# A change to a kernel

A Trainium2 kernel in Tile. Each change is traced through the code before it is run; then its result is given, and at the end why.

## The inputs

From the reference program:

~~~python
D_MODEL = 1024
BATCH = 1
SEQ = 1024
DEPTH = 1
CHUNK = 64
N_BRANCH = 3
BRANCH_WIDTH = D_MODEL // 2
POOL_WINDOWS = (2, 4, 8, 16)
N_POOL_GROUPS = len(POOL_WINDOWS)
POOL_GROUP = BRANCH_WIDTH // N_POOL_GROUPS
CONV_K = 3
SB_HEAD_DIM = 64
SB_HEADS = BRANCH_WIDTH // SB_HEAD_DIM
Q_BLOCK = 128
RMS_EPS = 1e-6
IN_SIZES = (BRANCH_WIDTH,) * 10 + (N_BRANCH * D_MODEL,)
N_IN = sum(IN_SIZES)
kernel_name = "hybrid_pool_conv_stickbreak_block"
_drawn_inputs = setup_inputs
def setup_inputs(seed: int = 0) -> dict:
    key = jax.random.key(seed)
    ks = jax.random.split(key, 10)
    f32 = jnp.float32
    x = jax.random.normal(ks[0], (BATCH, SEQ, D_MODEL), f32)
    pre_norm_g = 1.0 + 0.05 * jax.random.normal(ks[1], (DEPTH, D_MODEL), f32)
    w_in = jax.random.normal(ks[2], (DEPTH, D_MODEL, N_IN), f32) * D_MODEL ** -0.5
    pool_w = jax.random.normal(ks[3], (DEPTH, N_POOL_GROUPS, POOL_GROUP, POOL_GROUP), f32) * POOL_GROUP ** -0.5
    pool_scale = 1.0 + 0.1 * jax.random.normal(ks[4], (DEPTH, BRANCH_WIDTH), f32)
    conv_w = jax.random.normal(ks[5], (DEPTH, CONV_K, BRANCH_WIDTH), f32) * CONV_K ** -0.5
    conv_b = 0.01 * jax.random.normal(ks[6], (DEPTH, BRANCH_WIDTH), f32)
    w_branch = jax.random.normal(ks[7], (DEPTH, N_BRANCH, BRANCH_WIDTH, D_MODEL), f32) * BRANCH_WIDTH ** -0.5
    w_out = jax.random.normal(ks[8], (DEPTH, D_MODEL, D_MODEL), f32) * D_MODEL ** -0.5
    post_norm_g = 1.0 + 0.05 * jax.random.normal(ks[9], (DEPTH, D_MODEL), f32)
    return {"x": x, "pre_norm_g": pre_norm_g, "w_in": w_in, "pool_w": pool_w,
            "pool_scale": pool_scale, "conv_w": conv_w, "conv_b": conv_b,
            "w_branch": w_branch, "w_out": w_out, "post_norm_g": post_norm_g}
def setup_inputs(seed=0):
    import zlib
    import numpy as np
    out = dict(_drawn_inputs(seed))
    spreads = {}
    factors = {'conv_b': 8.0}
    for name, (base, spread) in spreads.items():
        noise = np.random.default_rng([zlib.crc32(name.encode()), seed]).standard_normal(out[name].shape)
        drawn = base * np.exp(spread * noise) if base else spread * noise
        out[name] = __import__('jax').numpy.asarray(drawn.astype(out[name].dtype))
    for name, factor in factors.items():
        out[name] = (out[name] * factor).astype(out[name].dtype)
    return out
~~~

## The kernel

This version passes the check below.

~~~python
from contextlib import ExitStack
import concourse.bass as bass
import concourse.tile as tile
from concourse import mybir
from concourse.masks import make_identity
from concourse._compat import with_exitstack
F32 = mybir.dt.float32
F32R = mybir.dt.float32r
AF = mybir.ActivationFunctionType
ALU = mybir.AluOpType
PSUM = bass.MemoryType.PSUM
P = 128
D = 1024
S = 1024
KB = D // P
HALF = 512
BW = 512
NB = BW // P
EPS = 1e-6
MASKED = -2.0 ** 60
WINDOWS = (2, 4, 8, 16)
PAD = 16
(POOL_V, POOL_G, CONV_X, CONV_GB, CONV_GC, CONV_G, SB_Q, SB_K, SB_V, SB_G, MERGE) = (4 * i for i in range(11))
HALVES = (slice(0, HALF), slice(HALF, S))
TOP, BOT = slice(0, 64), slice(64, P)
def f32(ap):
    return ap.bitcast(F32)
@with_exitstack
def hybrid_block_kernel(ctx, tc, x, g_pre, w_in, pool_w, pool_scale, conv_w, conv_b, w_branch, w_out, g_post, out):
    nc = tc.nc
    op = lambda name, bufs, **kw: ctx.enter_context(tc.tile_pool(name=name, bufs=bufs, **kw))
    const = op("const", 1)
    ps_g = op("ps_g", 3, space=PSUM)
    wraw = op("wraw", 3, side="right")
    wsp = op("wsp", 3)
    bigp = op("big", KB)
    def h_tiles(name):
        return [[bigp.tile([P, 4, HALF], F32R, tag="big", name=f"{name}{kh}_{t}") for t in range(2)] for kh in range(2)]
    hh, hl = h_tiles("hh"), h_tiles("hl")
    def block_halves(blocks):
        return [w_in[b, kh] for b in blocks for kh in range(2)]
    order = []
    for blocks in ([SB_K, SB_V], [SB_V + 1, SB_K + 1, SB_Q + 1], [SB_V + 2, SB_K + 2, SB_Q + 2],
                   [SB_G, SB_V + 3, SB_K + 3, SB_Q + 3], [SB_G + 1, SB_G + 2, SB_G + 3]):
        order += block_halves(blocks)
    ready = []
    def split(raw, hi, lo, eng):
        nc.scalar.copy(hi, raw)
        eng.tensor_tensor(out=lo, in0=raw, in1=f32(hi), op=ALU.subtract)
    def weight(raw, eng):
        hi = wsp.tile([P, HALF], F32R, tag="hi", name="w_hi")
        lo = wsp.tile([P, HALF], F32R, tag="lo", name="w_lo")
        split(raw, hi, lo, eng)
        return hi, lo
    def loaded(src, eng):
        raw = wraw.tile([P, HALF], F32, tag="raw", name="w_raw")
        nc.sync.dma_start(raw, src)
        return weight(raw, eng)
    def stationary():
        for n, src in enumerate(order):
            yield loaded(src, nc.vector if n < 4 else nc.gpsimd)
        first = plan[0][1]
        for kh in range(2):
            yield loaded(w_in[first[0], kh], nc.gpsimd)
        for d in range(KB):
            yield loaded(w_branch[2 * KB + d], nc.vector)
        for what, n in plan:
            if what == "branch":
                yield loaded(w_branch[n], nc.gpsimd)
            else:
                yield from pair_parts(n, n is first)
    source = stationary()
    def next_w(ahead=2):
        while len(ready) < 1 + ahead:
            got = next(source, None)
            if got is None:
                break
            ready.append(got)
        return ready.pop(0)
    plan = [("pair", (POOL_G + g, POOL_V + g)) for g in range(NB)]
    for c in range(NB):
        plan += [("pair", (CONV_X + c, CONV_GC + c)), ("pair", (CONV_GB + c, CONV_G + c))]
    for b in (2, 0, 1):
        for d in range(0, KB, 2):
            plan.append(("pair", (MERGE + b * KB + d, MERGE + b * KB + d + 1)))
            if b == 0 or b == 1 and d < 4:
                plan += [("branch", b * KB + d), ("branch", b * KB + d + 1)]
    plan += [("branch", KB + d) for d in range(4, KB)]
    held = {}
    def pair_parts(pair, first):
        a = {}
        for key, n, kh in (("11", pair[0], 0), ("21", pair[1], 0), ("22", pair[1], 1), ("12", pair[0], 1)):
            a[key] = held["raw"].tile([P, HALF], F32, tag="raw", name="s_raw")
            nc.sync.dma_start(a[key], w_in[n, kh])
        def total(a, b, how):
            o = held["sum"].tile([P, HALF], F32, tag="s", name="s")
            nc.vector.tensor_tensor(out=o, in0=a, in1=b, op=how)
            return o
        if not first:
            yield weight(a["11"], nc.gpsimd)
        s1 = total(a["21"], a["22"], ALU.add)
        s2 = total(s1, a["11"], ALU.subtract)
        yield weight(s2, nc.vector if first else nc.gpsimd)
        if not first:
            yield weight(a["12"], nc.gpsimd)
        yield weight(total(a["11"], a["21"], ALU.subtract), nc.gpsimd)
        yield weight(s1, nc.gpsimd)
        yield weight(a["22"], nc.gpsimd)
        yield weight(total(a["12"], s2, ALU.subtract), nc.gpsimd)
    expo = const.tile([P, 4], F32, name="expo")
    nc.gpsimd.memset(expo, -0.5)
    warm = const.tile([P, 1], F32, name="warm")
    nc.scalar.activation(warm, expo[:, 0:1], AF.Sigmoid)
    ident = const.tile([P, P], F32, name="ident")
    make_identity(nc, ident)
    ones = const.tile([P, 1], F32, name="ones")
    nc.gpsimd.memset(ones, 1.0)
    zeros = const.tile([P, 1], mybir.dt.bfloat16, name="zeros")
    ident_r = const.tile([P, P], F32R, name="ident_r")
    mask_r = const.tile([P, P], F32R, name="mask_r")
    pscale_sb = const.tile([P, NB], F32, name="pscale_sb")
    convw_sb = const.tile([P, NB, 3], F32, name="convw_sb")
    convb_sb = const.tile([P, NB], F32, name="convb_sb")
    rcnt = const.tile([P, 4, PAD], F32, name="rcnt")
    cnt = const.tile([P, PAD], F32, name="cnt")
    def load_small():
        nc.vector.memset(zeros, 0.0)
        nc.scalar.copy(ident_r, ident)
        future = wraw.tile([P, HALF], F32, tag="raw", name="future")[:, 0:P]
        nc.vector.memset(future, 0.0)
        nc.gpsimd.affine_select(out=future, in_=future, pattern=[[-1, P]], compare_op=ALU.is_gt, fill=MASKED, base=0,
                                channel_multiplier=1)
        nc.scalar.copy(mask_r, future)
        nc.sync.dma_start(pscale_sb, pool_scale)
        nc.sync.dma_start(convw_sb, conv_w)
        nc.sync.dma_start(convb_sb, conv_b)
        for t in range(PAD):
            nc.gpsimd.memset(cnt[:, t:t + 1], float(t + 1))
        for gi, w in enumerate(WINDOWS):
            nc.vector.tensor_scalar(out=rcnt[:, gi, :], in0=cnt, scalar1=float(w), scalar2=None, op0=ALU.min)
            nc.vector.reciprocal(out=rcnt[:, gi, :], in_=rcnt[:, gi, :])
    def half_block(ps, ws, t):
        n = 0
        for k in range(KB):
            hi, lo = ws[k // 4]
            a = slice(k % 4 * P, (k % 4 + 1) * P)
            for l, r in ((hi, hh), (hi, hl), (lo, hh)):
                nc.tensor.matmul(ps, l[:, a], r[k // 4][t][:, k % 4, :], start=(n == 0), stop=(n == 3 * KB - 1))
                n += 1
            yield k
    def block(post):
        ws = [next_w(), next_w()]
        for t in range(2):
            ps = ps_g.tile([P, HALF], F32, tag="g", name="g_ps")
            for k in half_block(ps, ws, t):
                if k == KB - 1:
                    post(t, ps)
                yield
    def run(gen):
        for _ in gen:
            pass
    def evict(o, ps, t):
        if t == 0:
            nc.scalar.copy(o, ps)
        else:
            nc.vector.tensor_copy(o, ps)
    def copy_into(o):
        return lambda t, ps: evict(o[:, HALVES[t]], ps, t)
    y_sb = []
    ysb_stack = ExitStack()
    ysb_pool = ysb_stack.enter_context(tc.tile_pool(name="ysb", bufs=4, side="right"))
    qk_stack = ExitStack()
    qkp = qk_stack.enter_context(tc.tile_pool(name="qk", bufs=3))
    def tmp_tile():
        return qkp.tile([P, S], F32, tag="tmp", name="tmp", bufs=2)
    ops = {}
    def part(tag, name, **kw):
        return qkp.tile([P, S], F32R, tag=tag, name=name, **kw)
    def sub(o, a, b):
        nc.vector.tensor_tensor(out=o, in0=a, in1=f32(b), op=ALU.subtract)
    def k_parts(p):
        def post(t, ps):
            ts = HALVES[t]
            if t == 0:
                ops["k", p] = [(part("k", "khi"), part("kl", "klo", bufs=3)) for _ in range(2)]
            for side, other, (hi, lo) in zip((TOP, BOT), (BOT, TOP), ops["k", p]):
                nc.scalar.copy(hi[side, ts], ps[side, :])
                sub(lo[side, ts], ps[side, :], hi[side, ts])
                nc.scalar.copy(hi[other, ts], ps[side, :])
                nc.scalar.copy(lo[other, ts], f32(lo[side, ts]))
        return post
    def q_parts(p):
        def post(t, ps):
            ts = HALVES[t]
            if t == 0:
                ops["q", p] = [part("q", "qa"), part("q", "qb")]
            for side, other, q in zip((TOP, BOT), (BOT, TOP), ops["q", p]):
                nc.scalar.copy(q[side, ts], ps[side, :])
                sub(q[other, ts], ps[side, :], q[side, ts])
        return post
    with tc.tile_pool(name="xp", bufs=1) as xp, tc.tile_pool(name="ps_s", bufs=2, space=PSUM) as ps_s:
        g_bc = xp.tile([P, D], F32, tag="g", name="g_bc")
        nc.scalar.dma_start(g_bc, g_pre.broadcast_to([P, D]))
        xns = []
        def normed(i):
            xt = xp.tile([P, D], F32, tag="xt", name="xt", bufs=8)
            nc.sync.dma_start(xt, x[i * P:(i + 1) * P, :])
            junk = xp.tile([P, D], F32, tag="junk", name="junk")
            ssq = xp.tile([P, 1], F32, tag="ssq", name="ssq", bufs=4)
            nc.scalar.activation(junk, xt, AF.Square, accum_out=ssq)
            var = xp.tile([P, 1], F32, tag="var", name="var", bufs=4)
            nc.vector.tensor_scalar(out=var, in0=ssq, scalar1=1.0 / D, scalar2=EPS, op0=ALU.mult, op1=ALU.add)
            r = xp.tile([P, 1], F32, tag="rstd", name="rstd", bufs=4)
            nc.gpsimd.tensor_tensor(out=r, in0=var, in1=expo[:, 0:1], op=ALU.pow)
            nc.vector.scalar_tensor_tensor(out=xt, in0=xt, scalar=r, in1=g_bc, op0=ALU.mult, op1=ALU.mult)
            xns.append(xt)
        def transposed(i):
            ts = slice(i % 4 * P, (i % 4 + 1) * P)
            for kh in range(2):
                tp = ps_s.tile([P, 4, P], F32, tag="xtp", name="xtp", bufs=4)
                for j in range(4):
                    k = 4 * kh + j
                    nc.tensor.transpose(tp[:, j, :], xns[i][:, k * P:(k + 1) * P], ident)
                hi, lo = hh[kh][i // 4][:, :, ts], hl[kh][i // 4][:, :, ts]
                nc.scalar.copy(hi, tp)
                nc.vector.tensor_tensor(out=lo, in0=tp, in1=f32(hi), op=ALU.subtract)
        for i in range(4):
            normed(i)
        first_w = [next_w(0), next_w(0)]
        for i in range(4):
            transposed(i)
        for i in range(4, 8):
            normed(i)
        q_w = qkp.tile([P, 2, S], F32R, tag="vc", name="q_w", bufs=1)
        second_w = []
        for kh, ks in enumerate(HALVES):
            raw = wraw.tile([P, HALF], F32, tag="raw", name="w_raw")
            nc.sync.dma_start(raw, w_in[SB_Q, kh])
            split(raw, q_w[:, 0, ks], q_w[:, 1, ks], nc.gpsimd)
            second_w.append((q_w[:, 0, ks], q_w[:, 1, ks]))
        blocks = list(zip((first_w, second_w), (k_parts(0), q_parts(0))))
        for t in range(2):
            for ws, post in blocks:
                ps = ps_g.tile([P, HALF], F32, tag="g", name="g_ps")
                run(half_block(ps, ws, t))
                if t == 0 and post is blocks[0][1]:
                    for i in range(4, 8):
                        transposed(i)
                post(t, ps)
    load_small()
    def silu_block(s):
        def post(t, ps):
            nc.scalar.activation(s[:, HALVES[t]], ps, AF.Sigmoid)
            nc.vector.tensor_tensor(out=s[:, HALVES[t]], in0=ps, in1=s[:, HALVES[t]], op=ALU.mult)
        return block(post)
    with tc.tile_pool(name="wt", bufs=3) as wtp, \
            tc.tile_pool(name="au", bufs=3) as au, tc.tile_pool(name="ps_z", bufs=2, space=PSUM) as ps_z, \
            tc.tile_pool(name="ps_w", bufs=2, space=PSUM) as ps_w, \
            tc.tile_pool(name="ps_o", bufs=1, space=PSUM) as ps_o:
        def k_block(p):
            yield from block(k_parts(p))
        def q_block(p):
            yield from block(q_parts(p))
        def v_block(p):
            t = tmp_tile()
            yield from block(copy_into(t))
            ops["vt", p] = t
            if p == 0:
                v_split(0)
        def v_split(p):
            t = ops["vt", p]
            vc = qkp.tile([P, KB, 2, P], F32R, tag="vc", name="vc", bufs=1)
            for b in range(2):
                tp = ps_w.tile([P, 4, 2, 64], F32, tag="tp", name="tp")
                for j in range(4):
                    tok = (4 * b + j) * P
                    nc.tensor.transpose(tp[:, j].rearrange("p a b -> p (a b)"), t[:, tok:tok + P], ident)
                js = slice(4 * b, 4 * b + 4)
                for s in range(2):
                    h_at, l_at = (TOP, BOT) if s == 0 else (BOT, TOP)
                    nc.scalar.copy(vc[:, js, s, h_at], tp[:, :, s, :])
                    sub(vc[:, js, s, l_at], tp[:, :, s, :], vc[:, js, s, h_at])
            ops["v", p] = vc
        def g_block(p):
            s = tmp_tile()
            yield from silu_block(s)
            ops["g", p] = s
            if p < 3:
                nc.gpsimd.tensor_tensor(out=y_sb[p], in0=y_sb[p], in1=s, op=ALU.mult)
        def fillers(p):
            gens = ([v_block(0), v_block(1), k_block(1), q_block(1)], [v_block(2), k_block(2), q_block(2)],
                    [g_block(0), v_block(3), k_block(3), q_block(3)], [g_block(1), g_block(2), g_block(3)])[p]
            for g in gens:
                yield from g
        def logits(p, s, i):
            n = (i + 1) * P
            q = ops["q", p][s]
            k, kl = ops["k", p][s]
            qs = slice(i * P, n)
            sp = au.tile([P, S], F32, tag="sp", name="sp", bufs=4)
            sn = au.tile([P, S], F32, tag="sn", name="sn", bufs=2)
            mid = (i + 1) // 2 * P if n > HALF else 0
            for c0, c1 in ((mid, n), (0, mid)):
                if c0 == c1:
                    continue
                w = c1 - c0
                z = ps_z.tile([P, HALF], F32, tag="z", name="z")
                nc.tensor.matmul(z[:, :w], q[:, qs], k[:, c0:c1], start=True, stop=False)
                if c1 == n:
                    nc.tensor.matmul(z[:, w - P:w], ident_r, mask_r, start=False, stop=False)
                nc.tensor.matmul(z[:, :w], q[:, qs], kl[:, c0:c1], start=False, stop=True)
                nc.scalar.activation(sn[:, c0:c1], z[:, :w], AF.Sigmoid, scale=-0.125)
                nc.scalar.activation(sp[:, c0:c1], z[:, :w], AF.Sigmoid, scale=0.125)
            rev = sn[:, 0:n][:, ::-1]
            nc.vector.tensor_tensor_scan(out=rev, data0=rev, data1=zeros.to_broadcast([P, n]), initial=1.0, op0=ALU.mult,
                                         op1=ALU.max)
            nc.gpsimd.tensor_tensor(out=sp[:, 0:n - 1], in0=sp[:, 0:n - 1], in1=sn[:, 1:n], op=ALU.mult)
            ops["w", p, s, i] = sp
        def transposes(p, s, i):
            sp = ops.pop(("w", p, s, i))
            key = ("wt", p, s, i // 2)
            wh, wl = ops.setdefault(key, ([], []))
            qsub = slice((i % 2) * P, (i % 2) * P + P)
            for c, j0 in enumerate(range(0, i + 1, 4)):
                j1 = min(i + 1, j0 + 4)
                m = j1 - j0
                if c >= len(wh):
                    wh.append(wtp.tile([P, 4, 2 * P], F32R, tag="wh", name="wh"))
                    wl.append(wtp.tile([P, 4, 2 * P], F32R, tag="wl", name="wl"))
                tp = ps_w.tile([P, 4, P], F32, tag="tp", name="tp")
                for j in range(j0, j1):
                    nc.tensor.transpose(tp[:, j - j0, :], sp[:, j * P:(j + 1) * P], ident)
                nc.scalar.copy(wh[c][:, 0:m, qsub], tp[:, 0:m, :])
                sub(wl[c][:, 0:m, qsub], tp[:, 0:m, :], wh[c][:, 0:m, qsub])
        def values(p, s, i):
            wh, wl = ops.pop(("wt", p, s, i // 2))
            vc = ops["v", p]
            rows, other = (BOT, TOP) if s else (TOP, BOT)
            if len(y_sb) <= p:
                y_sb.append(ysb_pool.tile([P, S], F32, tag="ysb", name="ysb"))
            o = ps_o.tile([P, 2 * P], F32, tag="o", name="o")
            for j in range(i + 1):
                cs = slice(0, 2 * P) if j < i else slice(P, 2 * P)
                for wt in (wl, wh):
                    nc.tensor.matmul(o[:, cs], vc[:, j, s, :], wt[j // 4][:, j % 4, cs],
                                     start=(j == 0 and wt is wl), stop=(j == i and wt is wh))
            low = au.tile([P, 2 * P], F32, tag="low", name="low", bufs=2)
            nc.scalar.copy(low[rows, :], o[other, :])
            nc.vector.tensor_tensor(out=y_sb[p][rows, (i - 1) * P:(i + 1) * P], in0=o[rows, :], in1=low[rows, :], op=ALU.add)
        steps = [(p, s, i) for p in range(4) for s in range(2) for i in range(KB)]
        LAG = 3
        AHEAD = 6
        fill = None
        for n in range(len(steps) + LAG + 1):
            if n < len(steps):
                p, s, i = steps[n]
                at = 8 * s + i
                if at == 0:
                    if fill is not None:
                        run(fill)
                    fill = fillers(p)
                    total = (64, 48, 64, 48)[p]
                    used = AHEAD
                    for _ in range(AHEAD):
                        next(fill, None)
                logits(p, s, i)
            else:
                at = 15
            if p == 3:
                done = total * (8 * s + i + 1 + max(0, n - len(steps) + 1)) // (16 + LAG)
            else:
                done = total * (at + 1) // 16
            quota = max(0, done - used)
            used += quota
            for _ in range(quota // 2):
                next(fill, None)
            if 0 <= n - LAG < len(steps):
                transposes(*steps[n - LAG])
            for _ in range(quota - quota // 2):
                next(fill, None)
            m = n - LAG - 1
            if m >= 0 and steps[m][2] % 2 == 1:
                values(*steps[m])
                if steps[m][1:] == (1, KB - 1) and steps[m][0] < 3:
                    v_split(steps[m][0] + 1)
        run(fill)
        for ts in HALVES:
            nc.vector.tensor_tensor(out=y_sb[3][:, ts], in0=y_sb[3][:, ts], in1=ops["g", 3][:, ts], op=ALU.mult)
    qk_stack.close()
    def pool_of(name, bufs, **kw):
        stack = ExitStack()
        return stack.enter_context(tc.tile_pool(name=name, bufs=bufs, reuse_waits="tile", **kw)), stack.close
    dram = op("dram", 1, space=bass.MemoryType.DRAM)
    def kept(name, n):
        return [dram.tile([P, S], F32, tag=f"{name}{i}", name=f"{name}{i}") for i in range(n)]
    proj_d, gp_d, gc_d, yp_d, yc_d = kept("proj", KB), kept("gp", KB), kept("gc", KB), kept("yp", NB), kept("yc", NB)
    def split_y(y, pool):
        hi = pool.tile([P, S], F32R, tag="yhi", name="yhi")
        lo = pool.tile([P, S], F32R, tag="ylo", name="ylo")
        split(y, hi, lo, nc.vector)
        return hi, lo
    def branch_proj(ys, weights, post, banks):
        whi, wlo = weights
        for t in range(2):
            pp = banks.tile([P, HALF], F32, tag="pp", name="pp")
            n = 0
            for k in range(NB):
                a = slice(k * P, (k + 1) * P)
                yh, yl = ys[k]
                for l, r in ((wlo, yh), (whi, yl), (whi, yh)):
                    nc.tensor.matmul(pp, l[:, a], r[:, HALVES[t]], start=(n == 0), stop=(n == 3 * NB - 1))
                    n += 1
            post(HALVES[t], pp)
    ps_p = op("ps_p", 3, space=PSUM)
    tpool = op("quarters", 6, reuse_waits="tile")
    (b11, b12), (b21, b22) = [[(hh[kh][t], hl[kh][t]) for t in range(2)] for kh in range(2)]
    def quarter(name):
        return tuple(tpool.tile([P, 4, HALF], F32R, tag="t", name=f"{name}{x}") for x in "hl")
    t1, t2, t3 = quarter("t1"), quarter("t2"), quarter("t3")
    t4 = b12
    ysp, close_ysp = pool_of("ysp", 4)
    stp, close_stp = pool_of("stp", 2)
    def build_quarters(j):
        def temp():
            return stp.tile([P, HALF], F32, tag="q", name="q", bufs=6)
        def whole(b):
            o = temp()
            nc.vector.tensor_tensor(out=o, in0=f32(b[0][:, j, :]), in1=f32(b[1][:, j, :]), op=ALU.add)
            return o
        def minus(a, b, q):
            o = temp()
            nc.vector.tensor_tensor(out=o, in0=a, in1=b, op=ALU.subtract)
            split(o, q[0][:, j, :], q[1][:, j, :], nc.vector)
            return o
        f12, f22 = whole(b12), whole(b22)
        d1 = minus(f12, whole(b11), t1)
        d2 = minus(f22, d1, t2)
        minus(f22, f12, t3)
        minus(whole(b21), d2, t4)
    def product(b):
        hi, lo = next_w()
        at_g = turn[0] % 5 < 3
        bank = ps_g.tile([P, HALF], F32, tag="g", name="g_ps") if at_g else held["q"].tile([P, HALF], F32, tag="q", name="q_ps")
        turn[0] += 1
        n = 0
        for j in range(4):
            a = slice(j * P, (j + 1) * P)
            for l, r in ((hi, b[0]), (hi, b[1]), (lo, b[0])):
                nc.tensor.matmul(bank, l[:, a], r[:, j, :], start=(n == 0), stop=(n == 11))
                n += 1
        return bank
    turn = [0]
    early = []
    early += [product(b11), product(b21)]
    y_parts = [split_y(y, ysp) for y in y_sb]
    ysb_stack.close()
    held["raw"] = op("sraw", 5, side="right", reuse_waits="tile")
    held["sum"] = op("ssum", 3, side="right", reuse_waits="tile")
    for d in range(KB):
        o = stp.tile([P, S], F32, tag="o", name="proj")
        branch_proj(y_parts, next_w(), lambda ts, pp: nc.scalar.copy(o[:, ts], pp), ps_p)
        nc.sync.dma_start(proj_d[d], o)
        if d % 2 == 0:
            build_quarters(d // 2)
    close_stp()
    close_ysp()
    gpool = op("gates", 4, side="right", reuse_waits="tile")
    tmps = op("tmps", 1, side="right", reuse_waits="tile")
    held["q"] = op("ps_q", 2, space=PSUM, reuse_waits="tile")
    def run_pair(fin0, fin1, mid=None):
        m1, u2, u3 = [tmps.tile([P, HALF], F32, tag=t, name=t) for t in ("m1", "u2", "u3")]
        p1, p2 = early or (product(b11), None)
        nc.scalar.copy(m1, p1)
        if p2 is not None:
            fin0(0, p2, m1)
            early.clear()
        added(u2, product(t2), m1)
        if p2 is None:
            fin0(0, product(b21), m1)
        added(u3, product(t3), u2)
        m5 = product(t1)
        added(u2, m5, u2)
        fin1(1, m5, u3)
        fin1(0, product(t4), u3)
        if mid is not None:
            mid()
        fin0(1, product(b22), u2)
    def added(o, ps, add):
        nc.vector.tensor_tensor(out=o, in0=ps, in1=add, op=ALU.add)
    def copy_fin(o):
        return lambda t, ps, add: added(o[:, HALVES[t]], ps, add)
    def gate_fin(g):
        def fin(t, ps, add):
            o = g[:, HALVES[t]]
            added(o, ps, add)
            nc.scalar.activation(o, o, AF.Sigmoid)
        return fin
    def summed(ps, add):
        u = gpool.tile([P, HALF], F32, tag="pr", name="u", bufs=2)
        added(u, ps, add)
        return u
    def silu_fin(s):
        def fin(t, ps, add):
            u = summed(ps, add)
            nc.scalar.activation(s[:, HALVES[t]], u, AF.Sigmoid)
            nc.vector.tensor_tensor(out=s[:, HALVES[t]], in0=u, in1=s[:, HALVES[t]], op=ALU.mult)
        return fin
    def times_fin(o):
        def fin(t, ps, add):
            u = summed(ps, add)
            nc.vector.tensor_tensor(out=o[:, HALVES[t]], in0=u, in1=o[:, HALVES[t]], op=ALU.mult)
        return fin
    def padded(pool, tag, bufs=1):
        return pool.tile([P, PAD + S], F32, tag=tag, name=tag, bufs=bufs)
    def conv_branch(pool, mid):
        for c in range(NB):
            xc = padded(pool, "pb2")[:, PAD:]
            z = padded(pool, "pb0")
            nc.vector.memset(z[:, 0:PAD], 0.0)
            run_pair(copy_fin(xc), copy_fin(z[:, PAD:]), mid if c == 0 else None)
            nc.vector.tensor_tensor(out=z[:, PAD:], in0=z[:, PAD:], in1=xc, op=ALU.mult)
            acc = padded(pool, "pb1")[:, PAD:]
            nc.vector.tensor_scalar(out=acc, in0=z[:, PAD - 2:PAD - 2 + S], scalar1=convw_sb[:, c, 0:1],
                                    scalar2=convb_sb[:, c:c + 1], op0=ALU.mult, op1=ALU.add)
            for j in (1, 2):
                nc.vector.scalar_tensor_tensor(out=acc, in0=z[:, PAD - 2 + j:PAD - 2 + j + S], scalar=convw_sb[:, c, j:j + 1],
                                               in1=acc, op0=ALU.mult, op1=ALU.add)
            s = gpool.tile([P, S], F32, tag="g", name="sig")
            run_pair(times_fin(acc), silu_fin(s))
            nc.vector.tensor_tensor(out=s, in0=acc, in1=s, op=ALU.mult)
            nc.sync.dma_start(yc_d[c], s)
    def pool_branch(pool):
        raw = wraw.tile([P, HALF], F32, tag="raw", name="pw")
        pw_hi = pool.tile([P, HALF], F32R, tag="pwh", name="pwh", bufs=1)
        pw_lo = pool.tile([P, HALF], F32R, tag="pwl", name="pwl", bufs=1)
        nc.sync.dma_start(raw, pool_w)
        split(raw, pw_hi, pw_lo, nc.vector)
        def mix(gi, s, ph, pl):
            a = slice(gi * P, (gi + 1) * P)
            for t in range(2):
                mx = ps_p.tile([P, HALF], F32, tag="pp", name="mx")
                for n, (l, r) in enumerate(((pw_lo, ph), (pw_hi, pl), (pw_hi, ph))):
                    nc.tensor.matmul(mx, l[:, a], r[:, HALVES[t]], start=(n == 0), stop=(n == 2))
                nc.vector.scalar_tensor_tensor(out=s[:, HALVES[t]], in0=mx, scalar=pscale_sb[:, gi:gi + 1],
                                               in1=s[:, HALVES[t]], op0=ALU.mult, op1=ALU.mult)
            nc.sync.dma_start(yp_d[gi], s)
        last = None
        for gi, w in enumerate(WINDOWS):
            v, nxt, spare = padded(pool, "v", 2), padded(pool, "pb1"), padded(pool, "pb2")
            cur = v
            for b_ in (v, nxt, spare):
                nc.vector.memset(b_[:, 0:PAD], 0.0)
            s = gpool.tile([P, S], F32, tag="g", name="sig")
            run_pair(silu_fin(s), copy_fin(v[:, PAD:]), last)
            sh = 1
            while sh < w:
                nc.vector.tensor_tensor(out=nxt[:, PAD:], in0=cur[:, PAD:], in1=cur[:, PAD - sh:PAD + S - sh], op=ALU.add)
                cur, nxt, spare = nxt, spare, nxt
                sh *= 2
            hd = pool.tile([P, PAD], F32, tag="phd", name="phd", bufs=1)
            nc.vector.tensor_tensor(out=hd, in0=cur[:, PAD:2 * PAD], in1=rcnt[:, gi, :], op=ALU.mult)
            nc.vector.scalar_tensor_tensor(out=nxt[:, PAD:], in0=cur[:, PAD:], scalar=1.0 / w, in1=v[:, PAD:],
                                           op0=ALU.mult, op1=ALU.subtract)
            nc.vector.tensor_tensor(out=nxt[:, PAD:2 * PAD], in0=hd, in1=v[:, PAD:2 * PAD], op=ALU.subtract)
            ph = gpool.tile([P, S], F32R, tag="g", name="ph")
            pl = gpool.tile([P, S], F32R, tag="g", name="pl")
            split(nxt[:, PAD:], ph, pl, nc.vector)
            last = lambda gi=gi, s=s, ph=ph, pl=pl: mix(gi, s, ph, pl)
        return last
    def gate_pair():
        gs = [gpool.tile([P, S], F32, tag="g", name="g") for _ in range(2)]
        run_pair(gate_fin(gs[0]), gate_fin(gs[1]))
        return gs
    def part_of(src, ts):
        o = gpool.tile([P, HALF], F32, tag="pr", name="pr", bufs=2)
        nc.sync.dma_start(o, src[:, ts])
        return o
    def parts_in_dram(d):
        return [part_of(proj_d[d], ts) for ts in HALVES]
    work, close_work = pool_of("work", 2)
    conv_branch(work, pool_branch(work))
    close_work()
    for d in range(0, KB, 2):
        prs = parts_in_dram(d)
        for i, g in enumerate(gate_pair()):
            for ts, pr in zip(HALVES, prs if i == 0 else parts_in_dram(d + 1)):
                nc.vector.tensor_tensor(out=g[:, ts], in0=g[:, ts], in1=pr, op=ALU.mult)
            nc.sync.dma_start(proj_d[d + i], g)
    ypp, close_ypp = pool_of("ypp", 4)
    def y_parts_of(srcs):
        parts = []
        for src in srcs:
            hi = ypp.tile([P, S], F32R, tag="yhi", name="yhi")
            lo = ypp.tile([P, S], F32R, tag="ylo", name="ylo")
            for ts in HALVES:
                split(part_of(src, ts), hi[:, ts], lo[:, ts], nc.vector)
            parts.append((hi, lo))
        return parts
    def merged(ys, d, g, prs, take):
        def post(ts, pp):
            nc.vector.tensor_tensor(out=g[:, ts], in0=pp, in1=g[:, ts], op=ALU.mult)
            nc.gpsimd.tensor_tensor(out=g[:, ts], in0=prs[0 if ts is HALVES[0] else 1], in1=g[:, ts], op=ALU.add)
            if take is not None:
                take(d, ts, g[:, ts])
        branch_proj(ys, next_w(), post, ps_p)
        if take is None:
            nc.sync.dma_start(proj_d[d], g)
    def gated(ys, pairs=KB // 2):
        for d in range(0, 2 * pairs, 2):
            prs = parts_in_dram(d)
            for i, g in enumerate(gate_pair()):
                merged(ys, d + i, g, prs if i == 0 else parts_in_dram(d + 1), None)
    m_parts = {}
    def take_merged(d, ts, m):
        if d not in m_parts:
            o = tpool.tile([P, 2, S], F32R, tag="t", name="m") if d < 4 else bigp.tile([P, 2, S], F32R, tag="big", name="m")
            m_parts[d] = (o[:, 0, :], o[:, 1, :])
        split(m, m_parts[d][0][:, ts], m_parts[d][1][:, ts], nc.vector)
    def out_weight(o, d, es):
        raw = wraw.tile([P, HALF], F32, tag="raw", name="wo_raw")
        nc.sync.dma_start(raw, w_out[d, :, es])
        split(raw, o[:, 0, :], o[:, 1, :], nc.gpsimd)
        return o[:, 0, :], o[:, 1, :]
    wo = ([], [])
    def taken_back():
        back = tpool.tile([P, 2, S], F32, tag="t", name="back")
        for d in range(KB):
            if d < 4:
                m = back[:, d % 2, :]
                nc.sync.dma_start(m, proj_d[d])
                take_merged(d, slice(0, S), m)
            if d % 2 == 0:
                o = bigp.tile([P, 4, HALF], F32R, tag="big", name="oh")
            wo[0].append(out_weight(o[:, d % 2 * 2:d % 2 * 2 + 2, :], d, HALVES[0]))
            yield d
    coming_back = taken_back()
    waiting = []
    def take(*merged_half):
        waiting.append(merged_half)
        if len(waiting) > 1:
            take_merged(*waiting.pop(0))
        next(coming_back, None)
    gated(y_parts_of(yp_d))
    y_conv = y_parts_of(yc_d)
    gated(y_conv, 2)
    gs = gate_pair() + gate_pair()
    next(coming_back)
    for d in range(4, KB):
        merged(y_conv, d, gs[d - 4], parts_in_dram(d), take)
    take_merged(*waiting.pop(0))
    for _ in coming_back:
        pass
    close_ypp()
    wo1p = op("wo1", KB, reuse_waits="tile")
    fin = op("fin", 1, reuse_waits="tile")
    late = tpool.tile([P, 2, S], F32, tag="t", name="late")
    gpost_sb, junk = late[:, 0, :], late[:, 1, 0:HALF]
    nc.sync.dma_start(gpost_sb, g_post.broadcast_to([P, D]))
    for d in range(KB):
        wo[1].append(out_weight(wo1p.tile([P, 2, HALF], F32R, tag="wo", name="wo"), d, HALVES[1]))
    def out_products(i, ps, ds, h, es):
        a = slice(i * P, (i + 1) * P)
        for d in ds:
            (mh, ml), (oh, ol) = m_parts[d], wo[h][d]
            for n, (l, r) in enumerate(((ml, oh), (mh, ol), (mh, oh))):
                nc.tensor.matmul(ps, l[:, a], r[:, es], start=(d == 0 and n == 0), stop=(d == KB - 1 and n == 2))
    turn = [0]
    def out_bank():
        turn[0] += 1
        return (ps_g.tile([P, HALF], F32, tag="g", name="o_ps") if turn[0] % 2
                else ps_p.tile([P, HALF], F32, tag="pp", name="o_ps"))
    def square(ps, var):
        ssq = fin.tile([P, 1], F32, tag="ssq", name="ssq", bufs=4)
        nc.scalar.activation(junk[:, 0:ps.shape[-1]], ps, AF.Square, accum_out=ssq)
        o = fin.tile([P, 1], F32, tag="var", name="var", bufs=S // P + 4)
        if var is None:
            nc.vector.tensor_scalar(out=o, in0=ssq, scalar1=1.0 / D, scalar2=EPS, op0=ALU.mult, op1=ALU.add)
        else:
            nc.vector.scalar_tensor_tensor(out=o, in0=ssq, scalar=1.0 / D, in1=var, op0=ALU.mult, op1=ALU.add)
        return o
    def scaled(ps, o, es):
        nc.vector.tensor_tensor(out=o, in0=ps, in1=gpost_sb[:, es], op=ALU.mult)
    kept_o, kept_var = [], []
    def first_half(i, ps):
        kept_var.append(square(ps, None))
        o = (held["raw"].tile([P, HALF], F32, tag="raw", name="o0") if i < 5
             else held["sum"].tile([P, HALF], F32, tag="s", name="o0"))
        scaled(ps, o, HALVES[0])
        kept_o.append(o)
    n_tok = S // P
    ahead = [ps_g.tile([P, HALF], F32, tag="g", name="o_ps") for _ in range(3)]
    for ds in (range(KB - 1), range(KB - 1, KB)):
        for i in range(3):
            out_products(i, ahead[i], ds, 0, slice(0, HALF))
    for i in range(n_tok):
        if i < 3:
            ps = ahead[i]
        else:
            ps = out_bank()
            out_products(i, ps, range(KB), 0, slice(0, HALF))
        first_half(i, ps)
    for i in range(n_tok):
        a = slice(i * P, (i + 1) * P)
        xr = gpool.tile([P, D], F32, tag="g", name="xr")
        nc.sync.dma_start(xr, x[a, :])
        o1 = gpool.tile([P, HALF], F32, tag="pr", name="o1", bufs=2)
        var = kept_var[i]
        pieces = (slice(0, HALF),) if i < n_tok - 1 else (slice(0, 256), slice(256, HALF))
        for es in pieces:
            ps = out_bank()[:, 0:es.stop - es.start]
            out_products(i, ps, range(KB), 1, es)
            var = square(ps, var)
            scaled(ps, o1[:, es], slice(HALF + es.start, HALF + es.stop))
        r = fin.tile([P, 1], F32, tag="rstd", name="rstd", bufs=2)
        nc.gpsimd.tensor_tensor(out=r, in0=var, in1=expo[:, 0:1], op=ALU.pow)
        for o, es in [(kept_o[i], HALVES[0])] + [(o1[:, es], slice(HALF + es.start, HALF + es.stop)) for es in pieces]:
            nc.vector.scalar_tensor_tensor(out=o, in0=o, scalar=r, in1=xr[:, es], op0=ALU.mult, op1=ALU.add)
            nc.sync.dma_start(out[a, es], o)
_INS = ["x", "pre_norm_g", "w_in", "pool_w", "pool_scale", "conv_w", "conv_b", "w_branch", "w_out", "post_norm_g"]
_OUTS = [((S, D), "float32")]
def kernel(**inputs):
    import numpy as _np
    import concourse.bacc as _bacc
    import concourse.tile as _tile
    from concourse import mybir as _mybir
    from concourse.bass_utils import run_bass_kernel_spmd as _run
    x = _np.asarray(inputs["x"]).reshape(S, D)
    v = {"x": x}
    v.update((name, _np.asarray(inputs[name])) for name in _INS[1:])
    rows = lambda a, n: a.reshape(n, P).T
    v["pre_norm_g"] = v["pre_norm_g"].reshape(1, D)
    nb = v["w_in"].shape[-1] // P
    v["w_in"] = v["w_in"].reshape(2, 4, P, nb, P).transpose(3, 0, 2, 1, 4).reshape(nb, 2, P, HALF)
    v["pool_w"] = v["pool_w"].reshape(NB, P, P).transpose(1, 0, 2).reshape(P, HALF)
    v["pool_scale"] = rows(v["pool_scale"], NB)
    v["conv_w"] = v["conv_w"].reshape(3, NB, P).transpose(2, 1, 0)
    v["conv_b"] = rows(v["conv_b"], NB)
    v["w_branch"] = v["w_branch"].reshape(3, NB, P, KB, P).transpose(0, 3, 2, 1, 4).reshape(3 * KB, P, HALF)
    v["w_out"] = v["w_out"].reshape(KB, P, D)
    v["post_norm_g"] = v["post_norm_g"].reshape(1, D)
    nc = _bacc.Bacc("TRN2", target_bir_lowering=False, num_devices=1)
    arrays, args = {}, []
    for name in v:
        a = _np.ascontiguousarray(v[name])
        arrays[f"in_{name}_dram"] = a
        args.append(nc.dram_tensor(f"in_{name}_dram", a.shape, _mybir.dt.from_np(a.dtype), kind="ExternalInput").ap())
    for i, (shape, dtype) in enumerate(_OUTS):
        dt = _mybir.dt.from_np(_np.dtype(dtype))
        args.append(nc.dram_tensor(f"out_{i}_dram", shape, dt, kind="ExternalOutput").ap())
    with _tile.TileContext(nc) as tc:
        hybrid_block_kernel(tc, *args)
    r = _run(nc, [arrays], core_ids=[0])
    return _np.asarray(r.results[0]["out_0_dram"]).reshape(1, S, D)
~~~

## The check

Each version is built for the chip and then run in the instruction-level simulator with its race detector on. The run must end, and the outputs must be finite and agree with the reference within bounds. A version can fail by a data race, a semaphore race, a deadlock, NaN or inf, wrong values, a read of memory that it has not written, or a refusal by the build. The simulator fills memory that was never written with NaN and refuses most reads of bytes that still belong to an earlier tile. Tile gives a tile its slot at its first write; tiles of one tag take their slots in the order in which the code first writes them, while other ready work may be reordered; a deadlock over slots is found when the kernel is built. The race detector takes semaphore waits and drains, with what follows from them, as order. Queue order serves between TensorE's matmuls and transposes, except in the row-tile case below; on another engine it does not order a compute instruction's write after an earlier compute instruction's read, whatever the distance. It also counts as data races, when nothing orders them, two engines on one PSUM bank and 32-partition quadrant, reads included; two matmuls from different row tiles of one tiling mode into one bank and quadrant; and two Pool instructions in which different Q7 cores both read or both write the same 16 partitions, the cores being counted from each operand's start partition. A wait on an engine's compute instruction covers its earlier compute instructions. Most reads of SBUF or PSUM bytes last written under another tensor's name are refused, padding included.

## Change 1, to the kernel above

~~~diff
--- before.py
+++ after.py
@@ -58,7 +58,7 @@
         return weight(raw, eng)
     def stationary():
         for n, src in enumerate(order):
-            yield loaded(src, nc.vector if n < 4 else nc.gpsimd)
+            yield loaded(src, nc.vector if 2 <= n < 4 else nc.gpsimd)
         first = plan[0][1]
         for kh in range(2):
             yield loaded(w_in[first[0], kh], nc.gpsimd)
@@ -139,13 +139,13 @@
         for gi, w in enumerate(WINDOWS):
             nc.vector.tensor_scalar(out=rcnt[:, gi, :], in0=cnt, scalar1=float(w), scalar2=None, op0=ALU.min)
             nc.vector.reciprocal(out=rcnt[:, gi, :], in_=rcnt[:, gi, :])
-    def half_block(ps, ws, t):
+    def half_block(ps, ws, t, cols=slice(0, HALF)):
         n = 0
         for k in range(KB):
             hi, lo = ws[k // 4]
             a = slice(k % 4 * P, (k % 4 + 1) * P)
             for l, r in ((hi, hh), (hi, hl), (lo, hh)):
-                nc.tensor.matmul(ps, l[:, a], r[k // 4][t][:, k % 4, :], start=(n == 0), stop=(n == 3 * KB - 1))
+                nc.tensor.matmul(ps[:, cols], l[:, a], r[k // 4][t][:, k % 4, cols], start=(n == 0), stop=(n == 3 * KB - 1))
                 n += 1
             yield k
     def block(post):
@@ -200,11 +200,12 @@
         return post
     with tc.tile_pool(name="xp", bufs=1) as xp, tc.tile_pool(name="ps_s", bufs=2, space=PSUM) as ps_s:
         g_bc = xp.tile([P, D], F32, tag="g", name="g_bc")
-        nc.scalar.dma_start(g_bc, g_pre.broadcast_to([P, D]))
         xns = []
         def normed(i):
             xt = xp.tile([P, D], F32, tag="xt", name="xt", bufs=8)
             nc.sync.dma_start(xt, x[i * P:(i + 1) * P, :])
+            if i == 1:
+                nc.sync.dma_start(g_bc, g_pre.broadcast_to([P, D]))
             junk = xp.tile([P, D], F32, tag="junk", name="junk")
             ssq = xp.tile([P, 1], F32, tag="ssq", name="ssq", bufs=4)
             nc.scalar.activation(junk, xt, AF.Square, accum_out=ssq)
@@ -224,29 +225,38 @@
                 hi, lo = hh[kh][i // 4][:, :, ts], hl[kh][i // 4][:, :, ts]
                 nc.scalar.copy(hi, tp)
                 nc.vector.tensor_tensor(out=lo, in0=tp, in1=f32(hi), op=ALU.subtract)
-        for i in range(4):
-            normed(i)
+        def q_weights():
+            for kh, ks in enumerate(HALVES):
+                raw = wraw.tile([P, HALF], F32, tag="raw", name="w_raw")
+                nc.sync.dma_start(raw, w_in[SB_Q, kh])
+                split(raw, q_w[:, 0, ks], q_w[:, 1, ks], nc.gpsimd)
+                yield q_w[:, 0, ks], q_w[:, 1, ks]
+        normed(0)
+        normed(1)
         first_w = [next_w(0), next_w(0)]
-        for i in range(4):
-            transposed(i)
+        transposed(0)
+        normed(2)
+        q_w = qkp.tile([P, 2, S], F32R, tag="vc", name="q_w", bufs=1)
+        second_w = list(q_weights())
+        transposed(1)
+        normed(3)
+        k_post, q_post = k_parts(0), q_parts(0)
+        k_ps, q_ps = [ps_g.tile([P, HALF], F32, tag="g", name="g_ps") for _ in range(2)]
+        run(half_block(k_ps, first_w, 0, slice(0, 256)))
+        transposed(2)
+        run(half_block(q_ps, second_w, 0, slice(0, 256)))
+        transposed(3)
         for i in range(4, 8):
             normed(i)
-        q_w = qkp.tile([P, 2, S], F32R, tag="vc", name="q_w", bufs=1)
-        second_w = []
-        for kh, ks in enumerate(HALVES):
-            raw = wraw.tile([P, HALF], F32, tag="raw", name="w_raw")
-            nc.sync.dma_start(raw, w_in[SB_Q, kh])
-            split(raw, q_w[:, 0, ks], q_w[:, 1, ks], nc.gpsimd)
-            second_w.append((q_w[:, 0, ks], q_w[:, 1, ks]))
-        blocks = list(zip((first_w, second_w), (k_parts(0), q_parts(0))))
-        for t in range(2):
-            for ws, post in blocks:
-                ps = ps_g.tile([P, HALF], F32, tag="g", name="g_ps")
-                run(half_block(ps, ws, t))
-                if t == 0 and post is blocks[0][1]:
-                    for i in range(4, 8):
-                        transposed(i)
-                post(t, ps)
+        for i, (ps, ws, post) in enumerate(((k_ps, first_w, k_post), (q_ps, second_w, q_post))):
+            for n in half_block(ps, ws, 0, slice(256, HALF)):
+                if i == 1 and n % 2 == 1:
+                    transposed(4 + n // 2)
+            post(0, ps)
+        for ws, post in ((first_w, k_post), (second_w, q_post)):
+            ps = ps_g.tile([P, HALF], F32, tag="g", name="g_ps")
+            run(half_block(ps, ws, 1))
+            post(1, ps)
     load_small()
     def silu_block(s):
         def post(t, ps):
@@ -592,14 +602,16 @@
         for src in srcs:
             hi = ypp.tile([P, S], F32R, tag="yhi", name="yhi")
             lo = ypp.tile([P, S], F32R, tag="ylo", name="ylo")
-            for ts in HALVES:
-                split(part_of(src, ts), hi[:, ts], lo[:, ts], nc.vector)
+            y = gpool.tile([P, S], F32, tag="g", name="y")
+            nc.sync.dma_start(y, src)
+            split(y, hi, lo, nc.vector)
             parts.append((hi, lo))
         return parts
     def merged(ys, d, g, prs, take):
         def post(ts, pp):
             nc.vector.tensor_tensor(out=g[:, ts], in0=pp, in1=g[:, ts], op=ALU.mult)
-            nc.gpsimd.tensor_tensor(out=g[:, ts], in0=prs[0 if ts is HALVES[0] else 1], in1=g[:, ts], op=ALU.add)
+            adder = nc.gpsimd if take is None else nc.vector
+            adder.tensor_tensor(out=g[:, ts], in0=prs[0 if ts is HALVES[0] else 1], in1=g[:, ts], op=ALU.add)
             if take is not None:
                 take(d, ts, g[:, ts])
         branch_proj(ys, next_w(), post, ps_p)
@@ -656,8 +668,6 @@
     late = tpool.tile([P, 2, S], F32, tag="t", name="late")
     gpost_sb, junk = late[:, 0, :], late[:, 1, 0:HALF]
     nc.sync.dma_start(gpost_sb, g_post.broadcast_to([P, D]))
-    for d in range(KB):
-        wo[1].append(out_weight(wo1p.tile([P, 2, HALF], F32R, tag="wo", name="wo"), d, HALVES[1]))
     def out_products(i, ps, ds, h, es):
         a = slice(i * P, (i + 1) * P)
         for d in ds:
@@ -667,7 +677,7 @@
     turn = [0]
     def out_bank():
         turn[0] += 1
-        return (ps_g.tile([P, HALF], F32, tag="g", name="o_ps") if turn[0] % 2
+        return (ps_g.tile([P, HALF], F32, tag="g", name="o_ps") if turn[0] > 3 and turn[0] % 2 == 0
                 else ps_p.tile([P, HALF], F32, tag="pp", name="o_ps"))
     def square(ps, var):
         ssq = fin.tile([P, 1], F32, tag="ssq", name="ssq", bufs=4)
@@ -699,6 +709,7 @@
             ps = out_bank()
             out_products(i, ps, range(KB), 0, slice(0, HALF))
         first_half(i, ps)
+        wo[1].append(out_weight(wo1p.tile([P, 2, HALF], F32R, tag="wo", name="wo"), i, HALVES[1]))
     for i in range(n_tok):
         a = slice(i * P, (i + 1) * P)
         xr = gpool.tile([P, D], F32, tag="g", name="xr")
~~~

### Trace

1. The hunks in order.
   - `stationary`: the low parts of weights n = 0 and 1 move from Vector to Pool (tags "raw", "hi", "lo").
   - `half_block`: gains `cols`, slicing `ps` and the moving operand.
   - `xp` prologue: the `g_bc` load leaves its place before `normed` and goes inside `normed`, under `if i == 1`, on the sync queue.
   - Prologue body: the order of `normed`, `transposed`, `next_w`, `q_w` and the products changes; `k_ps` and `q_ps` are built in two column halves.
   - `y_parts_of`: one [P, S] tile of tag "g" replaces two "pr" parts.
   - `merged`: the add goes to Vector when `take` is set.
   - Tail: the `wo[1]` loads move into the first token loop, and `out_bank` picks its banks differently.

2. `stationary`. Does `2 <= n < 4` give Pool an illegal operand? For n = 0 and 1 `split` issues `nc.scalar.copy(hi, raw)` and then `nc.gpsimd.tensor_tensor(out=lo, in0=raw, in1=f32(hi))`. All three are SBUF tiles starting at partition 0, so each Q7 core stays on its own 16 partitions. The Pool limit on PSUM is not touched. Legal.

3. `half_block` with `cols`. `k_ps` takes 24 matmuls into columns 0:256 with start at n = 0 and stop at n = 23. Later `slice(256, HALF)` issues another start in the same bank. By the Trainium skill's PSUM page, a first matmul clears the written bits of the whole bank but no data. The question is whether a sum is still open in 0:256. It is not: `run(half_block(k_ps, first_w, 0, slice(0, 256)))` has issued all 24 before the second group begins, and TensorE writes land in issue order. `q_ps` is a separate tile and so a separate bank. The sums survive.

4. Columns read by those products. The first halves read `hh[kh][0][:, k % 4, 0:256]` and the same of `hl`. `transposed(0)` writes 0:128 and `transposed(1)` writes 128:256, both called earlier. The second halves read 256:512, written by `transposed(2)` and `transposed(3)`, also earlier. Every byte has a writer.

5. The t = 1 columns. In the q pass, n runs 0..7, and odd n calls `transposed(4 + n // 2)`: n = 1 gives 4, n = 3 gives 5, n = 5 gives 6, n = 7 gives 7. `normed(4)` to `normed(7)` have run by then, so `xns[7]` exists. These put transposes between q matmuls, but into "xtp" banks, four of them beside three of "g": seven of eight. The t = 1 blocks follow with all columns written. No fault.

6. The `g_bc` move. Who writes `g_bc` before its first read? The allocation `g_bc = xp.tile([P, D], F32, tag="g", name="g_bc")` writes nothing. The old next line loaded it; that line is deleted. The only remaining writer is `nc.sync.dma_start(g_bc, g_pre.broadcast_to([P, D]))` under `if i == 1`.
   First trip, i = 0: `normed(0)` loads `xt`, skips the condition, runs Square with `accum_out=ssq`, forms `var`, forms `r`, and issues `nc.vector.scalar_tensor_tensor(out=xt, in0=xt, scalar=r, in1=g_bc, ...)`. That statement lies between two hunks and is unchanged, so it is part of `normed`.
   Second trip, i = 1: only here is the load issued, and then the second multiply reads it.

7. Could scheduling put the load ahead of the first read? Dependencies are recorded as instructions are traced. At the trace of trip 0, `g_bc` has no writer, so the read has no producer to wait on. The later DMA writes bytes that an earlier traced instruction reads, which makes it a write after a read: it must wait for the multiply of trip 0. The edge therefore runs the wrong way. No call order rescues it, since `normed(0)` precedes `normed(1)` in the new body and no other statement touches `g_bc`. A slot is also given only at the first write, which is after this read. So the first token tile is scaled by memory that was never written.

8. `q_w` and the raw ring. `next_w(0)` twice takes raw allocations 0 and 1; `q_weights` takes 2 and 3. The fourth waits for the first to be released by its copy and subtraction, both traced already. `q_w` is allocated before `list(q_weights())` runs, so the closure finds it, and each half of it is written by `split`. Later `vc` in `v_split` follows the last q matmul under one slot. This closes.

9. The post calls. `k_post` and `q_post` create their operand tiles at t = 0 and fill 0:512, then 512:1024 at t = 1. For both, `post(0, ps)` comes after the second column group. Full columns are read.

10. `y_parts_of`. `y` is [P, S] of tag "g", one of four slots, filled whole by `nc.sync.dma_start(y, src)` before `split`. Earlier users of that ring have their last reads traced already. `merged` on Vector: `prs[...]` and `g` are both SBUF at partition 0. Neither gives a fault.

11. The tail. `wo[1]` is appended for i = 0..7 in the first loop, and n_tok = KB = 8, so all eight exist before `out_products(i, ps, range(KB), 1, es)`. In the first loop `out_bank` is called five times with turns 1 to 5: "pp", "pp", "pp", "g", "pp". The fourth "pp" needs the first one's release, which `first_half(3, ps)` supplies earlier in the text. The "g" request needs `ahead[0]`, released by `first_half(0, ...)`. The rings turn over.

12. Weighing. The column split, the interleaved transposes, the "g" ring and the bank choice all close on printed lines. The `g_bc` read in `normed(0)` does not: it precedes its only writer in program order, on every schedule. It is met at the very first normalised tile, before any output could show NaN or a wrong value. The forecast is a refused read of never-written memory, whether reported while building or by the simulator.

Verdict before the run: it reads memory that it has not written, or goes out of bounds (chance of passing: 3 in 100).

### Result

The version read memory that it had not written, or went out of bounds.

~~~text
RuntimeError: Attempt to read data for sbuf tensor g_bc_109 (id: 26) accessed memory that's uninitialized
~~~

## Trying a fix

Steps 6 and 7 found it: g_bc_109 (id: 26) in the message is the tile `g_bc`, refused as uninitialized. A repair has to trace its load before trip 0's multiply; the condition `if i == 1:` is the fault, and the sync queue and the place after the `xt` load can stay.

~~~diff
--- before.py
+++ after.py
@@ -205,5 +205,5 @@
             xt = xp.tile([P, D], F32, tag="xt", name="xt", bufs=8)
             nc.sync.dma_start(xt, x[i * P:(i + 1) * P, :])
-            if i == 1:
+            if i == 0:
                 nc.sync.dma_start(g_bc, g_pre.broadcast_to([P, D]))
             junk = xp.tile([P, D], F32, tag="junk", name="junk")
~~~

With `i == 0` the one load of `g_bc` is traced before the first multiply, so all eight multiplies read after a write and wait for it. No tile, slot or byte is added. The remaining risk is a second fault hidden behind the early stop, chiefly in the column halves of `k_ps` and `q_ps` or in the tail's banks; steps 3, 8 and 11 found those in order, which makes a pass likely. Chance of passing: 90 in 100.

The patched version passed the check.

The pass confirms the cure: `g_bc` is loaded before its first multiply, with no order beyond what that read needs; the patched version was not run on a chip. The load stays on the sync queue, but is now traced ahead of the second token tile's load instead of behind it. A plain line before `normed(0)` would also do. The other hunks passed together, and none was proven alone.

## Why change 1 failed

Outside a run-time loop, a read depends only on writes traced before it; a write traced later can only be ordered after that read. Before the change, `nc.scalar.dma_start(g_bc, g_pre.broadcast_to([P, D]))` stood ahead of all `normed` calls and protected the same multiply.

On a chip the first token tile would be multiplied by whatever those SBUF bytes held, so 128 rows of the normalised input would be wrong (not run).

The trace in hindsight. The forecast was right, and by the real cause. Steps 6 and 7 decided it and hold. The recounts agree: 24 matmuls per column group, transposes 4 to 7 from odd n, seven of eight PSUM banks, and `out_bank` giving three "pp", one "g", one "pp" in the first loop. The first run was refused at `g_bc`, so it could not show the later values and orderings to be sound; slot deadlocks are looked for when the kernel is built, before that run. The patched version leaves the column split, the Pool subtraction, the "g" tile `y` and the tail as they are, and its pass bears them out together.

To carry over. When a shared constant's load is moved into a per-item helper behind an index condition, follow the helper's first call in the code's order and check that the load is traced before that call's own read. Outside a run-time loop, a write traced after a read cannot feed it.
